# A change to a kernel

A Trainium2 kernel in raw Bass. Each change is traced through the code before it is run; then its result is given, and at the end why.

## The inputs

From the reference program:

~~~python
D_MODEL = 1024
BATCH = 1
SEQ = 512
DEPTH = 1
DEC_BATCH = 8
DEC_SEQ = 4
PAST_LEN = 4096
PAGE_SIZE = 128
N_HEADS_M = 4
HEAD_DIM_M = 256
D_MLSTM = N_HEADS_M * HEAD_DIM_M
MLSTM_CHUNK = 64
POOL_WINDOWS = (2, 4, 8, 16)
N_POOL_GROUPS = 4
POOL_GROUP_DIM = 128
D_POOL = N_POOL_GROUPS * POOL_GROUP_DIM
POOL_BUF = 15
N_EXPERTS = 16
N_EXPERT_GROUPS = 4
EXPERTS_PER_GROUP = N_EXPERTS // N_EXPERT_GROUPS
TOP_K = 2
D_EXPERT = 512
N_IN = 4 * D_MLSTM + 2 * N_HEADS_M + D_POOL + 2 * D_MODEL
ALPHA = (2 * DEPTH) ** 0.25
BETA = (8 * DEPTH) ** -0.25
LN_EPS = 1e-5
kernel_name = "xlstm_pool_moe_hybrid_step"
_drawn_inputs = setup_inputs
def setup_inputs(seed: int = 0) -> dict:
    key = jax.random.key(seed)
    ks = jax.random.split(key, 24)
    nrm = jax.random.normal
    H, dh = N_HEADS_M, HEAD_DIM_M
    forget_bias = jnp.linspace(3.0, 6.0, H)[None, :] + 0.1 * nrm(ks[7], (DEPTH, H))
    input_bias = 0.1 * nrm(ks[8], (DEPTH, H))
    return {
        "x_prompt": nrm(ks[0], (BATCH, SEQ, D_MODEL), jnp.float32),
        "x_sample": nrm(ks[1], (DEC_BATCH, DEC_SEQ, D_MODEL), jnp.float32),
        "state_C": nrm(ks[2], (DEPTH, DEC_BATCH, H, dh, dh), jnp.float32) * dh ** -0.5,
        "state_n": 0.5 * nrm(ks[3], (DEPTH, DEC_BATCH, H, dh), jnp.float32),
        "state_m": 0.5 * nrm(ks[4], (DEPTH, DEC_BATCH, H), jnp.float32),
        "state_pool": nrm(ks[5], (DEPTH, DEC_BATCH, POOL_BUF, D_POOL), jnp.float32),
        "w_in": nrm(ks[6], (DEPTH, D_MODEL, N_IN), jnp.float32) * D_MODEL ** -0.5,
        "b_gate": jnp.concatenate([input_bias, forget_bias], axis=-1).astype(jnp.float32),
        "hn_gain": 1.0 + 0.02 * nrm(ks[9], (DEPTH, H, dh), jnp.float32),
        "w_pool": nrm(ks[10], (DEPTH, N_POOL_GROUPS, POOL_GROUP_DIM, POOL_GROUP_DIM), jnp.float32) * POOL_GROUP_DIM ** -0.5,
        "pool_scale": 1.0 + 0.1 * nrm(ks[11], (DEPTH, D_POOL), jnp.float32),
        "w_proj_a": nrm(ks[12], (DEPTH, D_MLSTM, D_MODEL), jnp.float32) * D_MLSTM ** -0.5,
        "w_proj_b": nrm(ks[13], (DEPTH, D_POOL, D_MODEL), jnp.float32) * D_POOL ** -0.5,
        "w_out": nrm(ks[14], (DEPTH, D_MODEL, D_MODEL), jnp.float32) * (BETA * D_MODEL ** -0.5),
        "ln1_g": 1.0 + 0.02 * nrm(ks[15], (DEPTH, D_MODEL), jnp.float32),
        "ln1_b": 0.02 * nrm(ks[16], (DEPTH, D_MODEL), jnp.float32),
        "ln2_g": 1.0 + 0.02 * nrm(ks[17], (DEPTH, D_MODEL), jnp.float32),
        "ln2_b": 0.02 * nrm(ks[18], (DEPTH, D_MODEL), jnp.float32),
        "w_router": nrm(ks[19], (D_MODEL, N_EXPERTS), jnp.float32) * D_MODEL ** -0.5,
        "b_router": 0.01 * nrm(ks[20], (N_EXPERTS,), jnp.float32),
        "w_e_gate": nrm(ks[21], (DEPTH, N_EXPERTS, D_MODEL, D_EXPERT), jnp.float32) * D_MODEL ** -0.5,
        "w_e_up": nrm(ks[22], (DEPTH, N_EXPERTS, D_MODEL, D_EXPERT), jnp.float32) * D_MODEL ** -0.5,
        "w_e_down": nrm(ks[23], (DEPTH, N_EXPERTS, D_EXPERT, D_MODEL), jnp.float32) * (BETA * D_EXPERT ** -0.5),
    }
def setup_inputs(seed=0):
    import zlib
    import numpy as np
    out = dict(_drawn_inputs(seed))
    spreads = {}
    factors = {}
    for name, (base, spread) in spreads.items():
        noise = np.random.default_rng([zlib.crc32(name.encode()), seed]).standard_normal(out[name].shape)
        drawn = base * np.exp(spread * noise) if base else spread * noise
        out[name] = __import__('jax').numpy.asarray(drawn.astype(out[name].dtype))
    for name, factor in factors.items():
        out[name] = (out[name] * factor).astype(out[name].dtype)
    return out
~~~

## The kernel

This version passes the check below. Parts that the changes do not touch are left out, as marked.

~~~python
from contextlib import ExitStack
import concourse.bass as bass
from concourse import mybir
ALU = mybir.AluOpType
ACT = mybir.ActivationFunctionType
F32 = mybir.dt.float32
F32R = mybir.dt.float32r
BF16 = mybir.dt.bfloat16
I32 = mybir.dt.int32
U32 = mybir.dt.uint32
AX = mybir.AxisListType
P = 128
DM = 1024
SEQ, DB, DT = 512, 8, 4
NS = DB * DT
N = SEQ + NS
PT = SEQ // P
NT = PT + 1
HALF = N // 2
H, DH = 4, 256
NG, GD, BUF = 4, 128, 15
NE, EG, DE = 16, 4, 512
KT = DM // P
VW = DH + 2
ALPHA = 2.0 ** 0.25
# ... lines 26 to 28 left out
XTRA = 8
ROWS = [P] * PT + [NS]
CONST = {}
def _const_columns():
    at = 0
# ... lines 34 to 40 left out
C_O, C_U, C_O3, C_GA0, C_PB, C_PA0, C_MIX, C_WO, C_MOE = 12, 15, 17, 18, 20, 22, 23, 32, 36
RAW_SLOTS, SPLIT_SLOTS, MOE_SLOTS, EXPERT_SLOTS = 3, 3, 6, 4
CHUNK = 2048
def _wide_order():
    order = [("X", i) for i in range(NT)] + [("G",)]
# ... lines 46 to 48 left out
    for h in range(H):
        if h:
            order += [("S", h - 1, 0), ("S", h - 1, 1)]
        order += head(h + 1) if h < H - 1 else [("O", c) for c in range(6)]
# ... lines 53 to 65 stand in the diff
        self.sem, self.base, self.count, self.per, self.turn = sem, 0, 0, 0, 0
    def value(self):
        return self.turn * self.per + (self.base + self.count) if self.per else self.base + self.count
    def mark(self, ins):
        ins.then_inc(self.sem, 1)
# ... lines 71 to 73 left out
        self.base, self.count, self.per, self.turn = self.base + self.count, 0, per, turn
    def end(self, turns):
        assert self.count == self.per, (self.count, self.per)
        self.base, self.count, self.per, self.turn = self.base + self.per * turns, 0, 0, 0
def build(nc, consts, x_prompt, x_sample, state_C, state_n, state_m, state_pool, w_in, b_gate, hn_gain, w_pool,
# ... lines 79 to 83 left out
    def sem(name):
        sems[name] = ctx.enter_context(nc.semaphore(name))
        return sems[name]
# ... lines 87 to 92 left out
    def place(name, shape, dt, offset):
        return nc.alloc_sbuf_tensor_at(name, shape, dt, offset=offset)
    def size(shape, dt=F32):
        n = WIDTH[dt]
        for s in shape[1:]:
            n *= s
        return (n + 31) // 32 * 32
    def keep(name, shape, dt=F32):
        t = place(name, shape, dt, cursor[0])
        cursor[0] += size(shape, dt)
        return t
# ... lines 104 to 107 left out
    def lay(start, end, *items):
        out = []
        for name, shape, dt in items:
            out.append(place(name, shape, dt, start))
            start += size(shape, dt)
        assert start <= end, (items[-1][0], start - end)
        return out
    cst = keep("cst", [P, CW])
    def const(name, rows=P):
        a, w = CONST[name]
        return cst[0:rows, a:a + w]
# ... lines 119 to 126 left out
    pscale = keep("pscale", [P, NG])
    nn = keep("nn", [NS, DH])
    ntr = keep("ntr", [P, 2, DB, H])
    ch = [keep("ch0", [P, 32]), keep("ch1", [P, 32])]
# ... lines 131 to 136 stand in the diff
    hmv = keep("hmv", [P, NT, 2])
    hve = keep("hve", [P, NT])
    hrs = keep("hrs", [P, NT])
    hnm = keep("hnm", [P, NT])
    brt = keep("brt", [P, NE])
    wr = keep("wr", [P, KT, NE])
# ... lines 143 to 146 left out
    at_raw = cursor[0]
    raw = keep("raw", [P, RAW_SLOTS, CHUNK])
    XW = KT * N + 96
# ... lines 150 to 152 left out
    end = cursor[0]
    assert end <= limit, (end - limit)
    r_moe = r1 + 31744
    XT_END, HT_END = r_xt + 2 * XW * 4, r1
# ... lines 157 to 187 left out
    (mxl,) = lay(r_pool, r_mx, ("mxl", [P, XW], F32R))
    (mxh,) = lay(r_mx, end, ("mxh", [P, XW], F32R))
    x1, lng, lnb = lay(r_xt, XT_END, ("x1", [P, NT, DM], F32), ("lng", [P, DM], F32), ("lnb", [P, DM], F32))
    after_ln = r_xt + NT * DM * 4 + 2 * DM * 4
# ... lines 192 to 203 stand in the diff
        ("ctl", [P, XTRA + 1], I32))
    xg0, xg1, xgh0, xgh1, xgl0, xgl1, gs, hs, ys0, ys1, oh2 = lay(
# ... lines 206 to 211 stand in the diff
    def expert_slot(n):
        s = n % EXPERT_SLOTS
        return (split_hi[:, s, :], split_lo[:, s, :]) if s < SPLIT_SLOTS else (last_hi[:], last_lo[:])
    ya, ybk = lay(r_moe, end, ("ya", [P, NT, DM], F32), ("ybk", [P, NT, DM], F32))
    psum = ctx.enter_context(nc.psum_tensor("psum", [P, 8, 512], F32))
    def wide(j):
        return psum[:, 2 * (j % 2):2 * (j % 2) + 2, :]
    def narrow(j):
        return psum[:, 4 + j % 2, :]
# ... lines 221 to 224 left out
    id_in, cst_in, par_in, gate_in, wg_in, nn_in, spn_in, wp_in, x1in, ln_in, wr_in = (
        sem(n) for n in (
            "id_in", "cst_in", "par_in", "gate_in", "wg_in", "nn_in", "spn_in", "wp_in", "x1in", "ln_in", "wr_in"))
    x_in = [sem(f"x_in{i}") for i in range(NT)]
    raw_in = [sem(f"raw_in{i}") for i in range(RAW_SLOTS)]
    raw2_in = [sem(f"raw2_in{i}") for i in range(MOE_SLOTS)]
    c_in, c_out, cp_out, outs, m_out, n_out, pool_out = (
        sem(n) for n in ("c_in", "c_out", "cp_out", "outs", "m_out", "n_out", "pool_out"))
    w_hi, w_lo = sem("w_hi"), sem("w_lo")
    z_done, t_done, h_done = sem("z_done"), sem("t_done"), sem("h_done")
    z_free = [sem("z_free0"), sem("z_free1")]
    t_free = [sem("t_free0"), sem("t_free1")]
    h_free = [sem("h_free0"), sem("h_free1")]
    x_hi_ok, wgh_ok, wgl_ok, wgz_ok = (sem(n) for n in ("x_hi_ok", "wgh_ok", "wgl_ok", "wgz_ok"))
    dve, act, pool = sem("dve_step"), sem("act_step"), sem("pool_step")
    gate_m, gate_l, row_ok, em_ok, rows_dve = (
        sem(n) for n in ("gate_m", "gate_l", "row_ok", "em_ok", "rows_dve"))
    ready = sem("ready")
    diag_ok, e_ok, n_ok, qm_ok, var_ok, rstd_ok, hn_ok, c_upd, cp_ok, = (
        sem(n) for n in ("diag_ok", "e_ok", "n_ok", "qm_ok", "var_ok", "rstd_ok", "hn_ok", "c_upd", "cp_ok",
                         ))
    pt_ok, po_ok, pbh_ok, hg_ok, gh_ok, gl_ok, = (
        sem(n) for n in ("pt_ok", "po_ok", "pbh_ok", "hg_ok", "gh_ok",
# ... lines 248 to 257 stand in the diff
    g_in = [sem("g_in0"), sem("g_in1")]
    ys_out = [sem("ys_out0"), sem("ys_out1")]
    oh2_ok, ix2_done, ix2_ok, held_ok = (sem(n) for n in ("oh2_ok", "ix2_done", "ix2_ok", "held_ok"))
    yg_in = [sem(f"yg_in{i}") for i in range(NT)]
    xal_ok, dve_tail = sem("xal_ok"), sem("dve_tail")
    fin_ok, v2_ok, r2_ok, c2_ok, n2_ok, g2_ok = (sem(n) for n in ("fin_ok", "v2_ok", "r2_ok", "c2_ok", "n2_ok", "g2_ok"))
    def z_room(eng, j):
        if j >= 2:
            eng.wait_ge(z_free[j % 2], j // 2)
    def z_evacuated(eng, j):
        eng.wait_ge(z_free[j % 2], j // 2 + 1)
    def t_room(eng, j):
        if j >= 2:
            eng.wait_ge(t_free[j % 2], j // 2)
    def t_evacuated(eng, j):
        eng.wait_ge(t_free[j % 2], j // 2 + 1)
# ... lines 274 to 278 left out
    def chunk_end(c):
        if c < C_O:
            return Z[(("Q", c // 3, 1), ("K", c // 3, 1), ("W", c // 3))[c % 3]]
        if c < C_U:
            return Z["O", 2 * (c - C_O) + 1]
        if c < C_O3:
            return Z["U", 2 * (c - C_U) + 1]
        if c == C_O3:
            return Z["O", 7]
        if c < C_PB:
            return Z["M", 0, 2 * (c - C_GA0) + 1]
        if c < C_PA0:
            return Z["PB", 4 * (c - C_PB) + 3]
# ... lines 292 to 303 stand in the diff
        nc.vector.tensor_tensor(split_lo[:, slot, :], raw[:, c % RAW_SLOTS, :], split_hi[:, slot, :].bitcast(F32),
                                ALU.subtract).then_inc(w_lo, 1)
    def product3(out, a_hi, a_lo, b_hi, b_lo, first, last):
        nc.tensor.matmul(out, a_lo, b_hi, start=first, stop=False)
        nc.tensor.matmul(out, a_hi, b_lo, start=False, stop=False)
        return nc.tensor.matmul(out, a_hi, b_hi, start=False, stop=last)
    o_gate = [sga, sgb, sga, sgb, sga, sgb, sg0, sg1]
    def xcols(t, k, a, n):
        return t[:, k * N + a:k * N + a + n]
    whole = lambda c: slice(c * P, (c + 1) * P)
    PB_AT = [0, 512, 896, 1152]
    block = ctx.enter_context(nc.Block())
    @block.sync
    def _(sp):
        def load_chunk(c, src, k=KT):
# ... lines 319 to 325 left out
        def load_state(h):
            for dt in range(2):
                src = state_C[0][:, h, dt * P:(dt + 1) * P, :].rearrange("b p e -> p b e")
# ... lines 329 to 407 left out
        def expert_chunk(slot, n_wait, wt, e, half):
            if n_wait is not None:
                sp.wait_ge(w_lo, n_wait)
            if wt is w_e_down:
                dst = raw2[:, slot, :].rearrange("p (k n) -> p k n", k=2)
                src = wt[0][bass.ds(e, 1)].rearrange("o (p k) n -> p (o k) n", p=P)[:, 2 * half:2 * half + 2, :]
            else:
                dst = raw2[:, slot, :].rearrange("p (k n) -> p k n", k=4)
                src = wt[0][bass.ds(e, 1)].rearrange("o (p k) n -> p (o k) n", p=P)[:, 4 * half:4 * half + 4, :]
# ... lines 417 to 423 left out
        def store_rows():
            for i in range(NT):
                sp.wait_ge(x1_ok, i + 1)
                r = ROWS[i]
# ... lines 428 to 434 stand in the diff
            for j, (wt, half) in enumerate(((w_e_up, 0), (w_e_up, 1), (w_e_down, 0), (w_e_down, 1),
                                            (w_e_gate, 0), (w_e_gate, 1))):
                n = 6 + j
# ... lines 438 to 443 left out
        sp.wait_ge(xa_ok, 1)
# ... lines 445 to 464 left out
    def _(pl):
        minus_half = const("half")
# ... lines 467 to 480 left out
        for b in range(0, XTRA, 4):
            pl.dma_start(y_slots[(NE + b) * P:(NE + b + 4) * P, :].rearrange("(b p) d -> p b d", p=P),
                         x_hi[:, 0:4 * DM].bitcast(F32).rearrange("p (b d) -> p b d", b=4)).then_inc(y_out, 16)
        for h in range(H):
            pl.wait_ge(var_ok, h + 1)
            nc.gpsimd.tensor_tensor(hrs[:], hve[:], minus_half, ALU.pow).then_inc(rstd_ok, 1)
        for t in range(4):
            for c in range(2):
# ... lines 489 to 506 stand in the diff
        def gather(e):
            idx = bass.IndirectOffsetOnAxis(ap=idx_i[:, e:e + 1].bitcast(U32), axis=0)
            pl.indirect_dma_start(xg[e % 2][:], None, x1_rows, idx).then_inc(g_in[e % 2], 16)
# ... lines 510 to 512 left out
        pl.wait_ge(idx_ok, 1)
        pl.wait_ge(x1_out, 16 * NT)
        gather(0)
# ... lines 516 to 521 stand in the diff
                store_y(e - 4)
        for e in range(NE - 4, NE):
            store_y(e)
# ... lines 525 to 556 left out
    def _(ac):
# ... lines 558 to 714 left out
        for t in range(1, 4):
# ... lines 716 to 719 left out
            dense_split_hi(ac, c)
            mix_sig(t, 2)
            mix_sig(t, 3)
# ... lines 723 to 753 stand in the diff
            nc.scalar.mul(x1[0:r, i, :], x1[0:r, i, :], ALPHA).then_inc(xal_ok, 1)
        def split_x(e):
            nc.scalar.copy(xgh[e % 2][:], wide(0).rearrange("p b (q t) -> p (b q) t", q=4)).then_inc(xgh_ok, 1)
        def split_h():
            nc.scalar.copy(hth[:], psum[:, 6, :].rearrange("p (q t) -> p q t", q=4)).then_inc(hth_ok, 1)
        def gate_sigmoid():
            nc.scalar.activation(gs[:], psum[:, 2, :], ACT.Sigmoid).then_inc(sig_ok, 1)
        def store_rows_out(e):
            nc.scalar.copy(ys[e % 2][:].rearrange("p (b n) -> p b n", b=2), psum[:, 4:6, :]).then_inc(ya_ok, 1)
# ... lines 763 to 774 left out
        def turn(e, odd, last=False, y_used=None):
            n0 = 10 if odd else 16
            more = 16 * e - (16 if odd else 32)
            for j in range(6):
                if j == 1:
                    ac.wait_ge(w_used, 6 * e)
                    ac.wait_ge(hs_ok, e)
                    gate_sigmoid()
                if j == 4 and not last:
                    ac.wait_ge(xt_done, e + 2)
                    split_x(0 if odd else 1)
                if j < 4 or not last:
                    expert_hi(n0 - 2 + j, w_used, 6 * e + (j - 1), more)
            ac.wait_ge(w_used, 6 * e + 4)
            if y_used is not None:
                ac.wait_ge(*y_used)
            store_rows_out(0 if odd else 1)
            ac.wait_ge(hi_done, e + 1)
            split_h()
# ... lines 794 to 823 left out
    def _(ve_):
        v = nc.vector
        st = Steps(dve)
        def step(ins):
            ve_.wait_ge(dve, st.mark(ins))
        def bc(ap, axis, shape):
            return ap.unsqueeze(axis).to_broadcast(shape)
# ... lines 831 to 1113 left out
        def mix(t):
# ... lines 1115 to 1123 left out
            for c in range(2):
                ve_.wait_ge(mxh_ok, 2 * t + c + 1)
                at = slice((2 * t + c) * N, (2 * t + c + 1) * N)
                v.tensor_tensor(mxl[:, at], sg[c][:], mxh[:, at].bitcast(F32), ALU.subtract).then_inc(mxl_ok, 1)
        mix(0)
        dense_split_lo(ve_, C_MIX + 2)
        for t in range(1, 4):
            dense_split_lo(ve_, C_MIX + 3 * t)
# ... lines 1132 to 1158 stand in the diff
                last = v.bn_stats(lst[0:r, i, q, :], x1[0:r, i, 512 * q:512 * q + 512])
            step(last)
            step(v.bn_aggr(hmv[0:r, i, :], lst[0:r, i].rearrange("p q s -> p (q s)")))
            v.tensor_scalar(hve[0:r, i:i + 1], hmv[0:r, i, 1:2], EPS, None, ALU.add).then_inc(var_sem, 1)
        def row_shift(i, rstd_sem, out_sem):
            r = ROWS[i]
            ve_.wait_ge(rstd_sem, i + 1)
            v.scalar_tensor_tensor(hnm[0:r, i:i + 1], hmv[0:r, i, 0:1], -1.0, hrs[0:r, i:i + 1], ALU.mult, ALU.mult
                                   ).then_inc(out_sem, 1)
        def row_bias(i, in_sem, out_sem):
# ... lines 1169 to 1187 stand in the diff
        v.tensor_tensor(lg[0:NS, PT, :], logits[0:NS, PT, :], brt[0:NS, :], ALU.add).then_inc(t_free[T_LOGIT % 2], 1)
        t_evacuated(ve_, T_LOGIT)
        mx = rsm[:, 0, 0:NT]
# ... lines 1191 to 1199 stand in the diff
            step(v.memset(out[:, :, 0:1], 0.0))
            for k in range(1, 4):
                v.tensor_tensor(tmp[:, :, 0:k + 1], val[:, :, k:k + 1].to_broadcast([P, groups, k + 1]),
# ... lines 1203 to 1212 left out
        gsc, grk, gtm = (rsm[:, q, :] for q in (1, 2, 3))
        step(v.tensor_reduce(gsc, by4(tmp_r), AX.X, ALU.add))
        g4 = lambda t: t.rearrange("p (i g) -> p i g", g=EG)
# ... lines 1216 to 1269 stand in the diff
        def silu(done):
            ve_.wait_ge(sig_ok, done + 1)
            ve_.wait_ge(dve, st.mark(v.tensor_tensor(gs[:], psum[:, 2, :], gs[:], ALU.mult)))
        def times_up():
            v.tensor_tensor(hs[:], psum[:, 3, :], gs[:], ALU.mult).then_inc(hs_ok, 1)
        def h_low():
            v.tensor_tensor(htl[:], psum[:, 6, :].rearrange("p (q t) -> p q t", q=4), hth[:].bitcast(F32),
                            ALU.subtract).then_inc(htl_ok, 1)
# ... lines 1278 to 1284 left out
        ve_.wait_ge(w_used, 4)
        times_up()
        ve_.wait_ge(xgh_ok, 2)
# ... lines 1288 to 1293 stand in the diff
                if j == 4:
                    ve_.wait_ge(w_used, 6 * e + 2)
                    times_up()
                    if not last:
                        ve_.wait_ge(xgh_ok, e + 2)
                        x_low(0 if odd else 1)
                if j < 4 or not last:
                    moe_split_lo(n0 + j, 6 * e + (C_MOE + 3 + j))
                if j == 1:
                    silu(e)
# ... lines 1304 to 1310 stand in the diff
            turn(2 * t + 2, False)
            st.end(NE // 2 - 2)
        turn(NE - 1, True, True)
# ... lines 1314 to 1318 left out
                step(v.tensor_copy(bx, const("block")[:, bass.ds(j, 1)]))
# ... lines 1320 to 1322 left out
                    last = v.tensor_tensor(oh2[:, a], bc(const("slot"), 1, [P, NT, P]), bc(dx[:, a, :], 2, [P, NT, P]),
                                           ALU.is_equal)
# ... lines 1325 to 1353 left out
        step = step2
        for i in range(NT + 2):
            if i < NT:
# ... lines 1357 to 1362 left out
                v.tensor_scalar(hve[0:r, i:i + 1], hmv[0:r, i, 1:2], EPS, None, ALU.add).then_inc(v2_ok, 1)
# ... lines 1364 to 1368 left out
    def _(pe):
        mm = nc.tensor.matmul
        ident = const("ident")
# ... lines 1372 to 1377 stand in the diff
            r, j = ROWS[i], Z["X", i]
            pe.wait_ge(x_in[i], 16)
            z_room(pe, j)
# ... lines 1381 to 1383 left out
            last.then_inc(z_done, 1)
# ... lines 1385 to 1394 left out
        def half(j, a, c, col_, rhs_hi, rhs_lo, kk=KT, ks=None):
# ... lines 1396 to 1398 left out
            for k in range(kk) if ks is None else ks:
                w_h, w_l = chunk(c, k, col_, P, kk)
# ... lines 1401 to 1407 left out
        def value_part(h, part, parts):
            pairs = [(i, k) for i in range(NT) for k in range(KT)]
            n = len(pairs) // parts
            for i, k in pairs[part * n:part * n + n]:
# ... lines 1412 to 1416 left out
                w_h, w_l = chunk(3 * h + 2, k, 0, DH)
# ... lines 1418 to 1580 left out
        for g in range(NG):
# ... lines 1582 to 1586 left out
            last.then_inc(z_done, 1)
# ... lines 1588 to 1593 left out
        pe.wait_ge(gl_ok, KT)
        for t in range(4):
            for q in range(0 if t else 4, 6):
# ... lines 1597 to 1649 stand in the diff
            for k in range(KT):
                last = nc.tensor.transpose(out[:, k, :], cols[:, k, :], ident)
            last.then_inc(xt_done, 1)
        def up(e, n, bank, half):
            hi, lo = expert_slot(n)
            for k in range(4):
                at = slice(k * DE, (k + 1) * DE)
# ... lines 1657 to 1660 left out
        def down(n, half):
            hi, lo = expert_slot(n)
            for k in range(2):
                for a in range(2):
                    at = slice(k * DM + a * 512, k * DM + a * 512 + 512)
# ... lines 1666 to 1684 left out
        def turn(e, odd, n0, next_rows, first=False):
            pe.wait_ge(xgl_ok, e + 1)
            for j in range(4):
                pe.wait_ge(w_lo, 6 * e + (C_MOE + j - 1))
                up(1 if odd else 0, n0 + j, 2 + j // 2, j % 2)
            if next_rows is not None:
                pe.wait_ge(*next_rows)
                rows_in(0 if odd else 1)
            pe.wait_ge(htl_ok, e)
            if not first:
                pe.wait_ge(ya_ok, e - 1)
            for j in range(4, 6):
                pe.wait_ge(w_lo, 6 * e + (C_MOE + j - 1))
                down(n0 + j, j - 4)
# ... lines 1699 to 1705 stand in the diff
        turn(NE - 1, True, 16, None)
        pe.wait_ge(htl_ok, NE)
        pe.wait_ge(ya_ok, NE - 1)
        for j in range(2):
            pe.wait_ge(w_lo, C_MOE + 95 + j)
# ... lines 1711 to 1779 left out
~~~

## The check

Each version is built for the chip and then run in the instruction-level simulator with its race detector on. The run must end, and the outputs must be finite and agree with the reference within bounds. A version can fail by a data race, a semaphore race, a deadlock, NaN or inf, wrong values, a read of memory that it has not written, or a refusal by the build. The simulator fills memory that was never written with NaN and refuses most reads of bytes that still belong to an earlier tile.

## Change 1, to the kernel above

~~~diff
--- before.py
+++ after.py
@@ -53,13 +53,17 @@
     order += [("U", g) for g in range(NG)] + [("S", H - 1, 0), ("S", H - 1, 1), ("O", 6), ("O", 7)]
     order += [("M", 0, q) for q in range(4)] + [("P", g) for g in range(NG)] + [("PB", c) for c in range(KT)]
     order += [("M", 0, 4), ("M", 0, 5)] + [("M", t, q) for t in range(1, 4) for q in range(6)]
-    order += [("WO", i) for i in range(8)] + [("XT", i) for i in range(NT)]
+    order += [("WO", 0), ("WO", 1)]
+    for i in range(NT):
+        order += [("T", i)] + ([("XT", i - 1)] if i else [])
+    order += [("XT", NT - 1)]
     return {unit: i for i, unit in enumerate(order)}
 Z = _wide_order()
-J_WO, J_XT = Z["WO", 0], Z["XT", 0]
-T_COL, T_SIL, T_N, T_HEAD, T_POOL, T_PREV, T_POUT, T_NOUT, T_LOGIT, T_POS, T_CNT, T_IDX = (
-    0, 1, 2, 3, 51, 52, 53, 54, 55, 56, 57, 58)
+J_WO = Z["WO", 0]
+T_COL, T_SIL, T_N, T_HEAD, T_POOL, T_PREV, T_POUT, T_NOUT, T_LOGIT, T_POS = (
+    0, 1, 2, 3, 51, 52, 53, 54, 55, 56)
 T_PER_HEAD = 12
+OH_FIRST = (0, 4, 10, NE)
 H_PER_HEAD = 18
 class Steps:
     def __init__(self, sem):
@@ -131,6 +135,7 @@
     ncols = keep("ncols", [P, 72])
     nrows = keep("nrows", [72, P])
     held = keep("held", [1, 1])
+    warm = keep("warm", [1, 1])
     rsx = keep("rsx", [P, 1])
     den = keep("den", [P, 2, NT])
     hst = keep("hst", [P, NT, 6])
@@ -192,12 +197,13 @@
     hth, htl = lay(after_ln, XT_END, ("hth", [P, 4, P], F32R), ("htl", [P, 4, P], F32R))
     raw2 = place("raw2", [P, MOE_SLOTS, CHUNK], F32, r_ht)
     assert r_ht + MOE_SLOTS * CHUNK * 4 <= r_moe
-    x1t, onehot = lay(r_moe, end, ("x1t", [P, KT, N], F32), ("onehot", [P, NT, NE, P], BF16))
-    rt = lay(r_moe + size([P, KT, N]) + NT * NE * P * 2, end, *[(f"rt{i}", [P, NT, NE], F32) for i in range(9)])
-    lg, pr, rk, tmp_r, sel, gate, s1, pos, dest = rt
-    (rsm,) = lay(after_ln, XT_END, ("rsm", [P, 6, NT * EG], F32))
-    gates_ab, dest_f, dx, cnt_v, ovf, incl, obase, zero16, idx_f, ovx, tok_bf, dest_i, idx_i, idx_c, ctl = lay(
-        after_ln + 2 * size([P, 4, P]), XT_END, ("gates_ab", [P, 2, NT], F32), ("dest_f", [P, 2, NT], F32),
+    at_route = at_raw + 2 * CHUNK * 4
+    x1t = [place(f"x1t{i}", [P, KT, P], F32, at_route + i * DM * 4) for i in range(2)]
+    onehot, s1, selb = lay(at_route, at_route + CHUNK * 4, ("onehot", [P, NT, 6, P], BF16), ("s1", [P, NT, NE], F32),
+                           ("selb", [P, NT, NE], BF16))
+    rsm, rk, before_b, ones_b, gates_ab, dest_f, dx, cnt_v, ovf, incl, obase, zero16, idx_f, ovx, tok_bf, dest_i, idx_i, idx_c, ctl = lay(
+        after_ln + 2 * size([P, 4, P]), XT_END, ("rsm", [P, 6, NT * EG], F32), ("rk", [P, NT, NE], F32),
+        ("before_b", [P, P], BF16), ("ones_b", [P, P], BF16), ("gates_ab", [P, 2, NT], F32), ("dest_f", [P, 2, NT], F32),
         ("dx", [P, 2, NT], F32), ("cnt_v", [P, NE], F32), ("ovf", [P, NE], F32), ("incl", [P, NE], F32),
         ("obase", [P, NE], F32), ("zero16", [P, NE], F32), ("idx_f", [P, 2 * NE], F32), ("ovx", [P, XTRA, NE], F32),
         ("tok_bf", [P, NT * 2], BF16), ("dest_i", [P, 2, NT], I32), ("idx_i", [P, NE], I32), ("idx_c", [P, 1], I32),
@@ -206,6 +212,10 @@
         r_moe, end, ("xg0", [P, DM], F32), ("xg1", [P, DM], F32), ("xgh0", [P, KT, P], F32R),
         ("xgh1", [P, KT, P], F32R), ("xgl0", [P, KT, P], F32R), ("xgl1", [P, KT, P], F32R), ("gs", [P, DE], F32),
         ("hs", [P, DE], F32), ("ys0", [P, DM], F32), ("ys1", [P, DM], F32), ("oh2", [P, 2, NT, P], BF16))
+    lg, pr, tmp_r, sel, gate, pos = lay(
+        r_moe + 9 * DM * 4 + 2 * NT * P * 2, end,
+        *[(n, [P, NT, NE], F32) for n in ("lg", "pr", "tmp_r", "sel", "gate", "pos")])
+    dest = lg
     xg, xgh, xgl, ys = (xg0, xg1), (xgh0, xgh1), (xgl0, xgl1), (ys0, ys1)
     last_hi = place("last_hi", [P, CHUNK], F32R, at_raw)
     last_lo = place("last_lo", [P, CHUNK], F32R, at_raw + CHUNK * 4)
@@ -248,10 +258,9 @@
                          "gl_ok", ))
     mt2_ok, mix_ok, mxh_ok, mxl_ok = (
         sem(n) for n in ("mt2_ok", "mix_ok", "mxh_ok", "mxl_ok"))
-    lv_ok, lr_ok, lc_ok, ln_ok, lg_ok, x1_out, x1_ok = (
-        sem(n) for n in ("lv_ok", "lr_ok", "lc_ok", "ln_ok", "lg_ok", "x1_out", "x1_ok"))
-    sh_ok, se_ok, sel_ok, oh_ok, idx_ok, xa_ok = (
-        sem(n) for n in ("sh_ok", "se_ok", "sel_ok", "oh_ok", "idx_ok", "xa_ok"))
+    lv_ok, lr_ok, x1_out, x1_ok = (sem(n) for n in ("lv_ok", "lr_ok", "x1_out", "x1_ok"))
+    sh_ok, se_ok, sel_ok, slot_ok, oh_ok, ix_done, idx_ok, xa_ok, bf_ok = (
+        sem(n) for n in ("sh_ok", "se_ok", "sel_ok", "slot_ok", "oh_ok", "ix_done", "idx_ok", "xa_ok", "bf_ok"))
     xt_done, xgh_ok, xgl_ok, w_used, sig_ok, hs_ok, hi_done, hth_ok, htl_ok, ya_ok, y_out = (
         sem(n) for n in ("xt_done", "xgh_ok", "xgl_ok", "w_used", "sig_ok", "hs_ok", "hi_done", "hth_ok",
                          "htl_ok", "ya_ok", "y_out"))
@@ -292,12 +301,21 @@
         if c < C_WO:
             t, q = divmod(c - C_PA0 + 2, 3)
             return Z["M", t, 2 * q + 1]
-        return J_WO + 2 * (c - C_WO) + 1
+        return Z["T", NT - 1]
     def dense_split_hi(eng, c):
         eng.wait_ge(raw_in[c % RAW_SLOTS], 16 * (c // RAW_SLOTS + 1))
         if c >= SPLIT_SLOTS:
             eng.wait_ge(z_done, chunk_end(c - SPLIT_SLOTS) + 1)
         nc.scalar.copy(split_hi[:, c % SPLIT_SLOTS, :], raw[:, c % RAW_SLOTS, :]).then_inc(w_hi, 1)
+    def out_split_hi(eng):
+        eng.wait_ge(raw_in[(C_WO + 3) % RAW_SLOTS], 16 * ((C_WO + 3) // RAW_SLOTS + 1))
+        eng.wait_ge(w_lo, C_WO + 2)
+        nc.scalar.copy(last_hi[:], raw[:, (C_WO + 3) % RAW_SLOTS, :]).then_inc(w_hi, 1)
+    def out_split_lo(eng):
+        eng.wait_ge(w_hi, C_WO + 4)
+        eng.wait_ge(w_lo, C_WO + 3)
+        nc.vector.tensor_tensor(last_lo[:], raw[:, (C_WO + 3) % RAW_SLOTS, :], last_hi[:].bitcast(F32), ALU.subtract
+                                ).then_inc(w_lo, 1)
     def dense_split_lo(eng, c):
         eng.wait_ge(w_hi, c + 1)
         slot = c % SPLIT_SLOTS
@@ -428,7 +446,6 @@
                 sp.dma_start(x1_rows[i * P:i * P + r, :], x1[0:r, i, :]).then_inc(x1_out, 16)
         store_rows()
         sp.wait_ge(x1_out, 16 * NT)
-        sp.wait_ge(lc_ok, NT)
         sp.dma_start(lng[:], ln2_g[0].partition_broadcast(P)).then_inc(ln_in, 16)
         sp.dma_start(lnb[:], ln2_b[0].partition_broadcast(P)).then_inc(ln_in, 16)
         with sp.Fori(1, NE - 1) as e:
@@ -489,18 +506,11 @@
                 z_evacuated(pl, Z["M", t, 2 + c])
                 z_evacuated(pl, Z["PB", 2 * t + c])
                 nc.gpsimd.tensor_tensor(sg[2 + c][:], sg[2 + c][:], yb[:, 2 * t + c, :], ALU.mult).then_inc(mt2_ok, 1)
-        for i in range(NT + 1):
-            if i < NT:
-                r = ROWS[i]
-                pl.wait_ge(lv_ok, i + 1)
-                nc.gpsimd.tensor_tensor(hrs[0:r, i:i + 1], hve[0:r, i:i + 1], minus_half[0:r, 0:1],
-                                        ALU.pow).then_inc(lr_ok, 1)
-            if i == 1:
-                pl.wait_ge(ln_in, 32)
-            if i:
-                r = ROWS[i - 1]
-                pl.wait_ge(ln_ok, i)
-                nc.gpsimd.tensor_tensor(x1[0:r, i - 1, :], x1[0:r, i - 1, :], lng[0:r, :], ALU.mult).then_inc(lg_ok, 1)
+        for i in range(NT):
+            r = ROWS[i]
+            pl.wait_ge(lv_ok, i + 1)
+            nc.gpsimd.tensor_tensor(hrs[0:r, i:i + 1], hve[0:r, i:i + 1], minus_half[0:r, 0:1],
+                                    ALU.pow).then_inc(lr_ok, 1)
         def hold():
             nc.gpsimd.tensor_tensor(held[:], minus_half[0:1, 0:1], minus_half[0:1, 0:1], ALU.add
                                     ).then_inc(held_ok, 1)
@@ -516,6 +526,8 @@
         gather(1)
         pl.wait_ge(y_out, 32)
         for e in range(2, NE):
+            if e in OH_FIRST:
+                pl.wait_ge(idx_ok, OH_FIRST.index(e) + 1)
             pl.wait_ge(xt_done, e - 1)
             gather(e)
             if e >= 4:
@@ -723,31 +735,26 @@
             dense_split_hi(ac, c + 1)
             mix_high(t)
             dense_split_hi(ac, c + 2)
-        dense_split_hi(ac, C_WO + 3)
+        out_split_hi(ac)
         def expert_hi(n, used_sem, used, in_more=0, slot=None):
             ac.wait_ge(raw2_in[n % MOE_SLOTS], in_more + 16 * (n // MOE_SLOTS + 1))
             ac.wait_ge(used_sem, used)
             hi, _ = expert_slot(n if slot is None else slot)
             nc.scalar.copy(hi, raw2[:, n % MOE_SLOTS, :]).then_inc(w_hi, 1)
+        def evac_x1t(i):
+            r, j = ROWS[i], Z["XT", i]
+            ac.wait_ge(z_done, j + 1)
+            src = wide(j).rearrange("p b (q t) -> p (b q) t", q=4)[:, :, 0:r]
+            nc.scalar.copy(x1t[i % 2][:, :, 0:r], src).then_inc(z_free[j % 2], 1)
+        for i in range(NT - 1):
+            evac_x1t(i)
         for n in range(3):
-            expert_hi(n, z_done, chunk_end(C_MOE + n - 3) + 1)
-        expert_hi(3, w_lo, C_MOE)
-        def evac_x1t(i):
-            ac.wait_ge(z_done, J_XT + i + 1)
-            r = ROWS[i]
-            src = wide(J_XT + i).rearrange("p b (q t) -> p (b q) t", q=4)[:, :, 0:r]
-            nc.scalar.copy(x1t[:, :, i * P:i * P + r], src).then_inc(z_free[(J_XT + i) % 2], 1)
-        for i in range(NT):
-            r = ROWS[i]
-            ac.wait_ge(lc_ok, i + 1)
-            nc.scalar.activation(x1[0:r, i, :], x1[0:r, i, :], ACT.Identity, scale=hrs[0:r, i:i + 1],
-                                 bias=hnm[0:r, i:i + 1]).then_inc(ln_ok, 1)
-            if i >= 2:
-                evac_x1t(i - 2)
-        evac_x1t(NT - 2)
+            expert_hi(n, z_done, Z["T", NT - 1] + 1)
         evac_x1t(NT - 1)
         ac.wait_ge(sh_ok, 1)
         nc.scalar.activation(pr[:], lg[:], ACT.Exp).then_inc(se_ok, 1)
+        expert_hi(3, z_done, Z["T", NT - 1] + 1)
+        nc.scalar.activation(warm[:], const("ones", 1)[:, 0:1], ACT.Sigmoid)
         ac.wait_ge(x1_out, 16 * NT)
         for i in range(NT):
             r = ROWS[i]
@@ -1132,27 +1139,22 @@
             dense_split_lo(ve_, C_MIX + 3 * t + 1)
             mix(t)
             dense_split_lo(ve_, C_MIX + 3 * t + 2)
+        out_split_lo(ve_)
         def moe_split_lo(n, hi_count):
             ve_.wait_ge(w_hi, hi_count)
             hi, lo = expert_slot(n)
             v.tensor_tensor(lo, raw2[:, n % MOE_SLOTS, :], hi.bitcast(F32), ALU.subtract).then_inc(w_lo, 1)
+        v.tensor_copy(before_b[:], const("before"))
+        v.tensor_copy(ones_b[:], const("ones"))
+        v.tensor_copy(tok_bf[:], const("tokid"))
+        v.memset(zero16[:], 0.0).then_inc(bf_ok, 1)
         ve_.wait_ge(x1in, 16 * NT)
-        for q in range(4):
-            at = slice(256 * q, 256 * q + 256)
-            j = J_WO + 2 * q
+        for a, (r, t) in enumerate(((P, slice(0, PT)), (NS, slice(PT, NT)))):
+            j = J_WO + a
             ve_.wait_ge(z_done, j + 1)
-            v.scalar_tensor_tensor(x1[:, 0:PT, at], x1[:, 0:PT, at], ALPHA,
-                                   wide(j).rearrange("p b (q n) -> p (b q) n", q=2), ALU.mult, ALU.add
+            src = wide(j).rearrange("p b (q n) -> p (b q) n", q=2)[0:r, 0:t.stop - t.start, :]
+            v.scalar_tensor_tensor(x1[0:r, t, 0:256], x1[0:r, t, 0:256], ALPHA, src, ALU.mult, ALU.add
                                    ).then_inc(z_free[j % 2], 1)
-            ve_.wait_ge(z_done, j + 2)
-            v.scalar_tensor_tensor(x1[0:NS, PT, at], x1[0:NS, PT, at], ALPHA, wide(j + 1)[0:NS, 0, 0:256], ALU.mult,
-                                   ALU.add).then_inc(z_free[(j + 1) % 2], 1)
-            if q == 0:
-                dense_split_lo(ve_, C_WO + 3)
-            elif q < 3:
-                moe_split_lo(q - 1, C_MOE + q)
-        z_evacuated(ve_, J_WO + 6)
-        z_evacuated(ve_, J_WO + 7)
         def row_stats(i, var_sem):
             r = ROWS[i]
             for q in range(2):
@@ -1169,19 +1171,24 @@
             r = ROWS[i]
             ve_.wait_ge(in_sem, i + 1)
             v.tensor_tensor(x1[0:r, i, :], x1[0:r, i, :], lnb[0:r, :], ALU.add).then_inc(out_sem, 1)
+        step(v.memset(lg[:], 0.0))
         ve_.wait_ge(ln_in, 32)
-        for i in range(NT + 2):
-            if i < NT:
-                row_stats(i, lv_ok)
-            if 1 <= i <= NT:
-                row_shift(i - 1, lr_ok, lc_ok)
-            if i >= 2:
-                row_bias(i - 2, lg_ok, x1_ok)
-        moe_split_lo(2, C_MOE + 3)
-        moe_split_lo(3, C_MOE + 4)
-        v.memset(lg[:], 0.0)
-        v.tensor_copy(tok_bf[:], const("tokid"))
-        step(v.memset(zero16[:], 0.0))
+        for i in range(NT):
+            r, j = ROWS[i], Z["T", i]
+            ve_.wait_ge(z_done, j + 1)
+            v.scalar_tensor_tensor(x1[0:r, i, 256:DM], x1[0:r, i, 256:DM], ALPHA,
+                                   wide(j).rearrange("p b n -> p (b n)")[0:r, 0:DM - 256], ALU.mult, ALU.add
+                                   ).then_inc(z_free[j % 2], 1)
+            z_evacuated(ve_, J_WO)
+            z_evacuated(ve_, J_WO + 1)
+            z_evacuated(ve_, j)
+            row_stats(i, lv_ok)
+            step(v.scalar_tensor_tensor(x1[0:r, i, :], x1[0:r, i, :], hmv[0:r, i, 0:1], lng[0:r, :], ALU.subtract,
+                                        ALU.mult))
+            ve_.wait_ge(lr_ok, i + 1)
+            v.scalar_tensor_tensor(x1[0:r, i, :], x1[0:r, i, :], hrs[0:r, i:i + 1], lnb[0:r, :], ALU.mult, ALU.add
+                                   ).then_inc(x1_ok, 1)
+        moe_split_lo(0, C_MOE + 1)
         ve_.wait_ge(t_done, T_LOGIT + 1)
         logits = narrow(T_LOGIT)[:, 0:NT * NE].rearrange("p (i e) -> p i e", i=NT)
         v.tensor_tensor(lg[:, 0:PT, :], logits[:, 0:PT, :], bc(brt[:], 1, [P, PT, NE]), ALU.add)
@@ -1191,9 +1198,6 @@
         step(v.tensor_reduce(mx, lg[:], AX.X, ALU.max))
         v.tensor_tensor(lg[:], lg[:], bc(mx, 2, [P, NT, NE]), ALU.subtract).then_inc(sh_ok, 1)
         ve_.wait_ge(se_ok, 1)
-        step(v.tensor_reduce(rsm[:, 1, 0:NT], pr[:], AX.X, ALU.add))
-        step(v.reciprocal(rsm[:, 0, 0:NT], rsm[:, 1, 0:NT]))
-        step(v.tensor_tensor(pr[:], pr[:], bc(rsm[:, 0, 0:NT], 2, [P, NT, NE]), ALU.mult))
         def rank(out, tmp, val, groups):
             step(v.tensor_tensor(out[:, :, 1:4], val[:, :, 0:1].to_broadcast([P, groups, 3]), val[:, :, 1:4],
                                  ALU.is_ge))
@@ -1216,54 +1220,67 @@
         rank(g4(grk), g4(gtm), g4(gsc), NT)
         step(v.tensor_scalar(gtm, grk, 0.5, None, ALU.is_lt))
         step(v.tensor_tensor(by4(sel), by4(sel), bc(gtm, 2, [P, NT * EG, 4]), ALU.mult))
-        v.tensor_tensor(sel[:], sel[:], bc(const("valid"), 2, [P, NT, NE]), ALU.mult).then_inc(sel_ok, 1)
+        v.tensor_tensor(selb[:], sel[:], bc(const("valid"), 2, [P, NT, NE]), ALU.mult).then_inc(sel_ok, 1)
         ve_.wait_ge(sel_ok, 1)
+        step(v.tensor_tensor(sel[:], sel[:], bc(const("valid"), 2, [P, NT, NE]), ALU.mult))
+        step(v.tensor_tensor(gate[:], pr[:], sel[:], ALU.mult))
+        step(v.tensor_reduce(rsm[:, 0, 0:NT], gate[:], AX.X, ALU.add))
         ve_.wait_ge(t_done, T_POS + 1)
+        counts = narrow(T_POS)[:, NT * NE:(NT + 1) * NE]
+        v.tensor_copy(cnt_v[:], counts)
         step(v.tensor_copy(pos[:], narrow(T_POS)[:, 0:NT * NE].rearrange("p (i e) -> p i e", i=NT)))
         step(v.scalar_tensor_tensor(tmp_r[:], pos[:], 1.0, sel[:], ALU.add, ALU.mult))
-        step(v.tensor_scalar(tmp_r[:], tmp_r[:], -1.0, None, ALU.add))
-        for i in range(NT):
-            v.tensor_tensor(onehot[:, i], bc(const("slot"), 1, [P, NE, P]), bc(tmp_r[:, i, :], 2, [P, NE, P]),
-                            ALU.is_equal).then_inc(oh_ok, 1)
-        step(v.tensor_tensor(gate[:], pr[:], sel[:], ALU.mult))
-        step(v.tensor_reduce(rsm[:, 0, 0:NT], gate[:], AX.X, ALU.add))
+        v.tensor_scalar(tmp_r[:], tmp_r[:], -1.0, None, ALU.add).then_inc(slot_ok, 1)
+        ve_.wait_ge(slot_ok, 1)
+        def slots_of(g):
+            e0, e1 = OH_FIRST[g], OH_FIRST[g + 1]
+            for i in range(NT):
+                last = v.tensor_tensor(onehot[:, i, 0:e1 - e0], bc(const("slot"), 1, [P, e1 - e0, P]),
+                                       bc(tmp_r[:, i, e0:e1], 2, [P, e1 - e0, P]), ALU.is_equal)
+            last.then_inc(oh_ok, 1)
+        slots_of(0)
         step(v.tensor_scalar(rsm[:, 0, 0:NT], rsm[:, 0, 0:NT], 1e-37, None, ALU.max))
         step(v.reciprocal(rsm[:, 4, 0:NT], rsm[:, 0, 0:NT]))
         step(v.tensor_tensor(gate[:], gate[:], bc(rsm[:, 4, 0:NT], 2, [P, NT, NE]), ALU.mult))
         step(v.tensor_scalar(s1[:], rk[:], 0.5, None, ALU.is_lt))
-        step(v.tensor_tensor(s1[:], s1[:], sel[:], ALU.mult))
-        step(v.tensor_tensor(tmp_r[:], gate[:], s1[:], ALU.mult))
-        step(v.tensor_reduce(gates_ab[:, 0, :], tmp_r[:], AX.X, ALU.add))
-        step(v.tensor_tensor(rk[:], sel[:], s1[:], ALU.subtract))
-        step(v.tensor_tensor(tmp_r[:], gate[:], rk[:], ALU.mult))
-        step(v.tensor_reduce(gates_ab[:, 1, :], tmp_r[:], AX.X, ALU.add))
-        ve_.wait_ge(t_done, T_IDX + 1)
-        step(v.tensor_copy(idx_f[:], narrow(T_IDX)[:, 0:2 * NE]))
-        pair = idx_f[:].rearrange("p (e q) -> p e q", q=2)
-        v.scalar_tensor_tensor(idx_i[:].unsqueeze(2), pair[:, :, 1:2], float(P), pair[:, :, 0:1], ALU.mult, ALU.add
-                               ).then_inc(idx_ok, 1)
-        ve_.wait_ge(t_done, T_CNT + 1)
-        step(v.tensor_copy(cnt_v[:], narrow(T_CNT)[:, 0:NE]))
-        step(v.tensor_scalar(ovf[:], cnt_v[:], float(P), None, ALU.is_gt))
-        for k in range(2, 5):
-            step(v.scalar_tensor_tensor(ovf[:], cnt_v[:], float(P * k), ovf[:], ALU.is_gt, ALU.add))
-        step(v.tensor_tensor_scan(incl[:], ovf[:], zero16[:], 0.0, ALU.add, ALU.add))
-        step(v.tensor_tensor(obase[:], incl[:], ovf[:], ALU.subtract))
-        step(v.tensor_tensor(obase[:], obase[:], const("expert"), ALU.subtract))
-        step(v.tensor_scalar(obase[:], obase[:], 15.0, None, ALU.add))
-        step(v.tensor_scalar(dest[:], pos[:], float(P), None, ALU.is_ge))
-        step(v.tensor_tensor(dest[:], dest[:], bc(obase[:], 1, [P, NT, NE]), ALU.mult))
-        step(v.tensor_tensor(dest[:], dest[:], bc(const("expert"), 1, [P, NT, NE]), ALU.add))
-        step(v.scalar_tensor_tensor(dest[:], dest[:], float(P), pos[:], ALU.mult, ALU.add))
-        for a, s_ in enumerate((s1, rk)):
-            step(v.tensor_tensor(tmp_r[:], dest[:], s_[:], ALU.mult))
-            step(v.tensor_reduce(dest_f[:, a, :], tmp_r[:], AX.X, ALU.add))
-        v.tensor_copy(dest_i[:], dest_f[:])
-        step(v.tensor_tensor(ovx[:], bc(incl[:], 1, [P, XTRA, NE]), bc(const("block"), 2, [P, XTRA, NE]), ALU.is_le))
-        step(v.tensor_reduce(cnt_v[:, 0:XTRA], ovx[:], AX.X, ALU.add))
-        step(v.tensor_scalar(cnt_v[:, 0:XTRA], cnt_v[:, 0:XTRA], float(NE - 1), None, ALU.min))
-        step(v.tensor_copy(cnt_v[:, XTRA:XTRA + 1], incl[:, NE - 1:NE]))
-        v.tensor_copy(ctl[:], cnt_v[:, 0:XTRA + 1]).then_inc(xa_ok, 1)
+        def rows_of(g):
+            e0, e1 = OH_FIRST[g], OH_FIRST[g + 1]
+            ve_.wait_ge(ix_done, g + 1)
+            step(v.tensor_copy(idx_f[:, 2 * e0:2 * e1], psum[:, 7, 2 * e0:2 * e1]))
+            pair = idx_f[:, 2 * e0:2 * e1].rearrange("p (e q) -> p e q", q=2)
+            v.scalar_tensor_tensor(idx_i[:, e0:e1].unsqueeze(2), pair[:, :, 1:2], float(P), pair[:, :, 0:1], ALU.mult,
+                                   ALU.add).then_inc(idx_ok, 1)
+        rows_of(0)
+        for n in range(1, 4):
+            moe_split_lo(n, C_MOE + n + 1)
+        def gates_and_slots():
+            choice = v.tensor_tensor
+            step(choice(s1[:], s1[:], sel[:], ALU.mult))
+            step(choice(lg[:], gate[:], s1[:], ALU.mult))
+            step(v.tensor_reduce(gates_ab[:, 0, :], lg[:], AX.X, ALU.add))
+            step(choice(rk[:], sel[:], s1[:], ALU.subtract))
+            step(choice(lg[:], gate[:], rk[:], ALU.mult))
+            step(v.tensor_reduce(gates_ab[:, 1, :], lg[:], AX.X, ALU.add))
+            step(v.tensor_scalar(ovf[:], cnt_v[:], float(P), None, ALU.is_gt))
+            for k in range(2, 5):
+                step(v.scalar_tensor_tensor(ovf[:], cnt_v[:], float(P * k), ovf[:], ALU.is_gt, ALU.add))
+            step(v.tensor_tensor_scan(incl[:], ovf[:], zero16[:], 0.0, ALU.add, ALU.add))
+            step(v.tensor_tensor(obase[:], incl[:], ovf[:], ALU.subtract))
+            step(v.tensor_tensor(obase[:], obase[:], const("expert"), ALU.subtract))
+            step(v.tensor_scalar(obase[:], obase[:], 15.0, None, ALU.add))
+            step(v.tensor_scalar(dest[:], pos[:], float(P), None, ALU.is_ge))
+            step(v.tensor_tensor(dest[:], dest[:], bc(obase[:], 1, [P, NT, NE]), ALU.mult))
+            step(v.tensor_tensor(dest[:], dest[:], bc(const("expert"), 1, [P, NT, NE]), ALU.add))
+            step(v.scalar_tensor_tensor(dest[:], dest[:], float(P), pos[:], ALU.mult, ALU.add))
+            for a, s_ in enumerate((s1, rk)):
+                step(v.tensor_tensor(gate[:], dest[:], s_[:], ALU.mult))
+                step(v.tensor_reduce(dest_f[:, a, :], gate[:], AX.X, ALU.add))
+            v.tensor_copy(dest_i[:], dest_f[:])
+            step(v.tensor_tensor(ovx[:], bc(incl[:], 1, [P, XTRA, NE]), bc(const("block"), 2, [P, XTRA, NE]), ALU.is_le))
+            step(v.tensor_reduce(cnt_v[:, 0:XTRA], ovx[:], AX.X, ALU.add))
+            step(v.tensor_scalar(cnt_v[:, 0:XTRA], cnt_v[:, 0:XTRA], float(NE - 1), None, ALU.min))
+            step(v.tensor_copy(cnt_v[:, XTRA:XTRA + 1], incl[:, NE - 1:NE]))
+            v.tensor_copy(ctl[:], cnt_v[:, 0:XTRA + 1]).then_inc(xa_ok, 1)
         def x_low(e):
             v.tensor_tensor(xgl[e % 2][:], wide(0).rearrange("p b (q t) -> p (b q) t", q=4),
                             xgh[e % 2][:].bitcast(F32), ALU.subtract).then_inc(xgl_ok, 1)
@@ -1288,6 +1305,7 @@
         x_low(1)
         ve_.wait_ge(hth_ok, 1)
         h_low()
+        slots_of(1)
         def turn(e, odd, last=False):
             n0 = 8 if odd else 14
             for j in range(6):
@@ -1304,7 +1322,11 @@
             ve_.wait_ge(hth_ok, e + 1)
             h_low()
         turn(1, True)
+        rows_of(1)
+        slots_of(2)
         turn(2, False)
+        rows_of(2)
+        gates_and_slots()
         with ve_.Fori(1, NE // 2 - 1) as t:
             st.loop(t - 1, 2)
             turn(2 * t + 1, True)
@@ -1372,6 +1394,8 @@
         def chunk(c, k, a, n, kk=KT):
             slot, w = c % SPLIT_SLOTS, CHUNK // kk
             at = slice(k * w + a, k * w + a + n)
+            if c == C_WO + 3:
+                return last_hi[:, at], last_lo[:, at]
             return split_hi[:, slot, at], split_lo[:, slot, at]
         pe.wait_ge(id_in, 16)
         for i in range(NT):
@@ -1597,53 +1621,69 @@
                 hi, lo = (g_hi, g_lo) if q >= 4 else (x_hi, x_lo)
                 project(Z["M", t, q], C_MIX + 3 * (t - 1) + q // 2, (q % 2) * P, hi, lo)
         pe.wait_ge(mxl_ok, KT)
-        for q in range(4):
-            pe.wait_ge(w_lo, C_WO + q + 1)
-            for i in range(NT):
-                j = J_WO + 2 * q + i // PT
-                if i % PT == 0:
-                    z_room(pe, j)
-                out = wide(j).rearrange("p b (q n) -> p (b q) n", q=2)[:, i % PT, :]
-                for k in range(KT):
-                    w_h, w_l = chunk(C_WO + q, k, 0, 256)
-                    last = product3(out, xcols(mxh, k, i * P, P), xcols(mxl, k, i * P, P), w_h, w_l, k == 0,
-                                    k == KT - 1)
-                if i >= PT - 1:
-                    last.then_inc(z_done, 1)
+        def out_rows(i, q, out):
+            for k in range(KT):
+                w_h, w_l = chunk(C_WO + q, k, 0, 256)
+                last = product3(out, xcols(mxh, k, i * P, P), xcols(mxl, k, i * P, P), w_h, w_l, k == 0, k == KT - 1)
+            return last
+        pe.wait_ge(w_lo, C_WO + 1)
         for i in range(NT):
-            r, j = ROWS[i], J_XT + i
+            j = J_WO + i // PT
+            if i % PT == 0:
+                z_room(pe, j)
+            last = out_rows(i, 0, wide(j).rearrange("p b (q n) -> p (b q) n", q=2)[:, i % PT, :])
+            if i >= PT - 1:
+                last.then_inc(z_done, 1)
+        def rest_of_rows(i):
+            j = Z["T", i]
+            z_room(pe, j)
+            for q in range(1, 4):
+                pe.wait_ge(w_lo, C_WO + q + 1)
+                last = out_rows(i, q, wide(j).rearrange("p b (q n) -> p (b q) n", q=2)[:, q - 1, :])
+            last.then_inc(z_done, 1)
+        def x1_columns(i):
+            r, j = ROWS[i], Z["XT", i]
             pe.wait_ge(x1_ok, i + 1)
             z_room(pe, j)
             out = wide(j).rearrange("p b (q t) -> p (b q) t", q=4)
             for k in range(KT):
                 last = nc.tensor.transpose(out[:, k, 0:r], x1[0:r, i, whole(k)], ident[0:r, 0:r])
             last.then_inc(z_done, 1)
+        def logits_in(i):
+            r = ROWS[i]
+            z_evacuated(pe, Z["XT", i])
+            for k in range(KT):
+                last = mm(narrow(T_LOGIT)[0:r, i * NE:(i + 1) * NE], x1t[i % 2][:, k, 0:r], wr[:, k, :],
+                          start=k == 0, stop=k == KT - 1)
+            return last
         pe.wait_ge(wr_in, 16)
         t_room(pe, T_LOGIT)
-        for i in range(NT):
-            r = ROWS[i]
-            z_evacuated(pe, J_XT + i)
-            for k in range(KT):
-                last = mm(narrow(T_LOGIT)[0:r, i * NE:(i + 1) * NE], x1t[:, k, i * P:i * P + r], wr[:, k, :],
-                          start=k == 0, stop=k == KT - 1)
-        last.then_inc(t_done, 1)
+        rest_of_rows(0)
+        for i in range(1, NT):
+            rest_of_rows(i)
+            if i >= 2:
+                logits_in(i - 2)
+            x1_columns(i - 1)
+        logits_in(NT - 2)
+        x1_columns(NT - 1)
+        logits_in(NT - 1).then_inc(t_done, 1)
+        pe.wait_ge(bf_ok, 1)
         pe.wait_ge(sel_ok, 1)
-        for i in range(NT):
-            out = narrow(T_POS)[:, i * NE:(i + 1) * NE]
-            for k in range(i):
-                mm(out, const("ones"), sel[:, k, :], start=k == 0, stop=False)
-            last = mm(out, const("before"), sel[:, i, :], start=i == 0, stop=True)
-        last.then_inc(t_done, 1)
-        t_evacuated(pe, T_LOGIT)
-        for i in range(NT):
-            last = mm(narrow(T_CNT)[:, 0:NE], const("ones"), sel[:, i, :], start=i == 0, stop=i == NT - 1)
-        last.then_inc(t_done, 1)
-        pe.wait_ge(oh_ok, NT)
-        for e in range(NE):
-            for i in range(NT):
-                last = mm(narrow(T_IDX)[:, 2 * e:2 * e + 2], onehot[:, i, e, :], tok_bf[:, 2 * i:2 * i + 2],
-                          start=i == 0, stop=i == NT - 1)
-        last.then_inc(t_done, 1)
+        t_room(pe, T_POS)
+        out = narrow(T_POS)
+        chosen = selb[:].rearrange("p i e -> p (i e)")
+        mm(out[:, 0:NE], before_b[:], chosen[:, 0:NE], start=True, stop=True)
+        for k in range(1, NT + 1):
+            mm(out[:, k * NE:(NT + 1) * NE], ones_b[:], chosen[:, 0:(NT + 1 - k) * NE], start=k == 1, stop=False)
+        mm(out[:, NE:NT * NE], before_b[:], chosen[:, NE:NT * NE], start=False, stop=True).then_inc(t_done, 1)
+        def rows_of(g):
+            pe.wait_ge(oh_ok, g + 1)
+            for e in range(OH_FIRST[g], OH_FIRST[g + 1]):
+                for i in range(NT):
+                    last = mm(psum[:, 7, 2 * e:2 * e + 2], onehot[:, i, e - OH_FIRST[g], :], tok_bf[:, 2 * i:2 * i + 2],
+                              start=i == 0, stop=i == NT - 1)
+            last.then_inc(ix_done, 1)
+        rows_of(0)
         def rows_in(e):
             out = wide(0).rearrange("p b (q t) -> p (b q) t", q=4)
             cols = xg[e % 2][:].rearrange("t (p k) -> t k p", k=KT)
@@ -1699,7 +1739,11 @@
             pe.wait_ge(hs_ok, e + 1)
             hidden_in()
         turn(1, True, 4, (g_in[0], 32), first=True)
-        with pe.Fori(1, NE // 2 - 1) as t:
+        rows_of(1)
+        turn(2, False, 10, (g_in[1], 32))
+        rows_of(2)
+        turn(3, True, 16, (g_in[0], 48))
+        with pe.Fori(2, NE // 2 - 1) as t:
             turn(2 * t, False, 10, (g_in[1], 16 * t + 16))
             turn(2 * t + 1, True, 16, (g_in[0], 16 * t + 32))
         turn(NE - 2, False, 10, (g_in[1], 16 * (NE // 2)))
~~~

### Trace

1. The hunks in order.
 - Wide order: WO 8→2 units, T0..T4 interleaved with XT. OH_FIRST=(0,4,10,16).
 - `warm` is added.
 - x1t, onehot, s1 and selb move into raw slot 2. rsm, rk, before_b and ones_b go after htl; lg, pr, tmp_r, sel, gate and pos go past oh2.
 - Semaphores slot_ok, ix_done and bf_ok are added; lc_ok, ln_ok and lg_ok are removed.
 - Chunk C_WO+3 is split into last_hi/last_lo.
 - SP drops `lc_ok`. Pool drops the gain multiply and adds idx_ok waits at e=4 and e=10.
 - ACT evacuates x1t into two buffers and splits expert chunks 0..2.
 - DVE has a new layernorm, router, grouped slots and late gates.
 - PE has row-wise output, interleaved logits, packed positions and counts, index sums in bank 7, and turns 2 and 3 unrolled.

2. Last chunk. Does last_hi overwrite the raw data it reads? C_WO=32, so chunk 35 is in slot 35%3=2. last_hi is slot 0 (chunk 33) and last_lo is slot 1 (chunk 34). ACT waits `w_lo, C_WO + 2`=34, so 33 is split. DVE waits w_hi 36 and w_lo 35, so 34 is split. raw_in[2] needs 16*12, and chunks 2,5,..,35 are twelve loads. Sound.

3. Slot 2 reuse. x1t takes 2*4096=8192 bytes, the slot exactly. ACT writes x1t0 after z_done of XT0, which follows x1_ok, T0 and w_lo 36, so raw slot 2 has been read. onehot 5*6*128*2=7680, s1 320, selb 160: 8160 ≤ 8192. selb, the first of these written, comes after t_done of the logits, when PE has finished x1t. The largest group has 6 experts, as onehot allows.

4. Small area. XT_END-after_ln = 35584-20480-8192=6912; less 4096 leaves 2816. The sum is 480+320+256+256, then 3*64, 5*64, 128, 512, 32, 64, 64, 32, 64 = 2720. It fits, with 96 bytes spare.

5. before_b starts at r_xt+32768+800, inside the second XW block of the x area. Is PE still reading it? The q<4 projections of t=3 precede q=4,5 in PE order, and Pool's multiply waits for M(3,3). mix(3) on DVE, which precedes the copies, consumes gated results of those units; its first waits are left out. The printed `mxh_ok` wait of 2t+2 puts the copies behind the final mixing.

6. Expert area. 9*4096+2*5*128*2=39424 is exactly the end of oh2, so router tiles do not touch xg, xgh, ys or oh2. They end at 41344, against 40768 before and 40960 for ya/ybk. `lay` asserts against end, whose value is left out. `step(v.memset(lg[:], 0.0))` now runs while PE still reads mxh for T units. mxh is at r_mx for 17792 bytes; r_mx is in unprinted lines, so overlap cannot be decided. Kept as residual risk.

7. Wide ring. With WO0 at J: T0 J+2, T1 J+3, XT0 J+4, T2 J+5, XT1 J+6, T3 J+7, XT2 J+8, T4 J+9, XT3 J+10, XT4 J+11. PE issues T0, T1, XT0, T2, L0, XT1, T3, L1, XT2, T4, L2, XT3, L3, XT4, L4: the same order. Every unit gets one z_free increment (DVE for WO and T, ACT for XT). XT0 waits for T0's release, XT4 for T4's. evac_x1t(2) refills x1t0 after XT2, issued after L0; the Trainium skill's TensorE page says matmuls complete in program order.

8. Deadlock among ACT, DVE and PE? ACT evacuates 0..3, splits 0..2 on T4, then evacuates 4. DVE's `moe_split_lo(0, ...)` needs w_hi 37, after XT3, which needs x1_ok 4, already issued. Expert chunk 3 overwrites last_hi after T4 is done, which is PE's last use of chunk 35. No cycle.

9. Layernorm. (x-mean)*g, then *rstd+b. DVE steps between the two, lr_ok covers hrs, and ln_in is waited before. SP reloads lng/lnb after x1_out for all rows, which follows x1_ok 5, the last reader. The removed lc_ok wait is therefore covered.

10. Counts. k=1 adds sel[i-1] to columns 16..95 with start, k=2 adds sel[i-2] to 32..95, up to k=5. Columns 80..95 receive all five tiles, the total; before_b adds to 0..15 and 16..79. The start at k=1 clears bank bits, but columns 0..15 are finished. The PSUM page says only bits are cleared and `last_mm` has no effect, so on the chip columns 80..95 without a stop are readable. Inputs are 0/1 in bf16, exact.

11. t_room(T_POS) demands t_free[0] ≥ 28, that is evacuations of even units 0..54. T_NOUT is 54; the line releasing it is left out. It is a convention of this ring, though not shown.

12. Softmax without division: the rank order per row is unchanged and gates are renormalised by their sum. selb is read into PE; sel is rewritten in place after sel_ok. slot_ok orders tmp_r before the one-hots.

13. Bank 7. DVE reads group 0 after ix_done 1; PE writes group 1 only after oh_ok 2, incremented after that read was stepped. Group 2 needs oh_ok 3, after rows_of(1) on DVE. onehot is rewritten after the matching ix_done. Bank 6 hidden transposes do not share bank 7. No collision.

14. Gathers. gather(4) needs idx_ok 2: DVE slots_of(1), PE turn 1, PE rows_of(1), DVE rows_of(1). None needs gather(4). PE turn 3 is the first that does (g_in[0] 48). store_y(0) follows gather(4), and ys0 is needed again in ACT turn 3. gather(10) needs idx_ok 3, given after DVE turn 2. The unrolled waits 32 and 48 equal the loop's values at t=1.

15. Late gates use s1, rk, sel, gate, pos and lg, all intact past oh2 or in slot 2. cnt_v is copied before bank 4 is used for down products, because those wait for htl_ok, issued later on DVE. xa_ok is waited by SP after its loop.

16. Forecast: no fault follows from printed lines. The riskiest new access is the early lg memset near mxh, with no closing line printed; a data race would be the first failure there. The next riskiest, bank 7, is closed by `oh_ok`. A pass is likely.

Verdict before the run: it passes the check (chance of passing: 75 in 100).

### Result

The version passed the check.

## Why change 1 passed

A near version read memory that it had not written, or went out of bounds:

~~~text
RuntimeError: Attempt to read data for sbuf tensor held_65 (id: 22) accessed memory that's uninitialized
~~~

From that version to this one:

~~~diff
--- before.py
+++ after.py
@@ -136,4 +136,5 @@
     nrows = keep("nrows", [72, P])
     held = keep("held", [1, 1])
+    warm = keep("warm", [1, 1])
     rsx = keep("rsx", [P, 1])
     den = keep("den", [P, 2, NT])
@@ -259,5 +260,4 @@
         sem(n) for n in ("mt2_ok", "mix_ok", "mxh_ok", "mxl_ok"))
     lv_ok, lr_ok, x1_out, x1_ok = (sem(n) for n in ("lv_ok", "lr_ok", "x1_out", "x1_ok"))
-    warm_ok = sem("warm_ok")
     sh_ok, se_ok, sel_ok, slot_ok, oh_ok, ix_done, idx_ok, xa_ok, bf_ok = (
         sem(n) for n in ("sh_ok", "se_ok", "sel_ok", "slot_ok", "oh_ok", "ix_done", "idx_ok", "xa_ok", "bf_ok"))
@@ -755,5 +755,5 @@
         nc.scalar.activation(pr[:], lg[:], ACT.Exp).then_inc(se_ok, 1)
         expert_hi(3, z_done, Z["T", NT - 1] + 1)
-        nc.scalar.activation(held[:], held[:], ACT.Sigmoid).then_inc(warm_ok, 1)
+        nc.scalar.activation(warm[:], const("ones", 1)[:, 0:1], ACT.Sigmoid)
         ac.wait_ge(x1_out, 16 * NT)
         for i in range(NT):
~~~

The risk that mattered is the table-warming activation that ACT issues after `expert_hi(3, ...)`. Its result is thrown away, but its operand is still a real read. In this version it is `nc.scalar.activation(warm[:], const("ones", 1)[:, 0:1], ACT.Sigmoid)`. The source is a column of `cst`, which DVE has already used through `const("ones")` before the `sh_ok` that ACT waited on. The target is its own cell, `keep("warm", [1, 1])`, which no printed line reads, so its missing increment orders nothing that matters.

The near version had `activation(held[:], held[:], ACT.Sigmoid)`. The message names `held_65` as uninitialized. The only printed writer of `held` is Pool's `hold()`, whose calls are left out; the message shows that none had written it by then. Its `then_inc(warm_ok, 1)` supplies no earlier value.

The rule comes from the check and the message: a read of bytes never written can fail, whatever becomes of the result.

The wide ring, the packed counts and bank 7 hold by `z_room`, the shifted `start=k == 1` sums and `oh_ok`.

The trace in hindsight. The forecast was right. Steps 7, 8, 10, 13 and 14 carry it, closing the ring order, the split handshake, the counts, bank 7 and the gathers; their numbers recount. The near fault's place was missed: step 1 names `warm` and no later step asks what its activation reads.

Step 15 is false: "all intact past oh2 or in slot 2". `rk` is in neither; it is laid out beside `rsm` in the area after `htl`, where it is still intact.

Steps 5, 6 and 11 rested on left-out lines. The simulated pass shows no race in that run from the early `lg` memset, the `before_b` placement or the `T_POS` room wait; a chip run is not run.

To carry over. When a change adds a dummy instruction only to load an activation table, check its source operand like any other: who wrote those bytes before it issues, and whether its target is a cell that nobody else uses.
